# A change to a kernel

A Trainium2 kernel in raw Bass. Each change is traced through the code before it is run; then its result is given, and at the end why.

## The inputs

From the reference program:

~~~python
D_MODEL = 1024
BATCH = 1
SEQ = 256
DEPTH = 2
HEAD_DIM = 64
RWKV_DIM = 3 * D_MODEL // 8
CONV_DIM = D_MODEL // 4
ATTN_DIM = D_MODEL - RWKV_DIM - CONV_DIM
RWKV_HEADS = RWKV_DIM // HEAD_DIM
CONV_GROUPS = CONV_DIM // HEAD_DIM
ATTN_HEADS = ATTN_DIM // HEAD_DIM
DECAY_LORA = 32
ICLR_LORA = 32
VRES_LORA = 16
GATE_LORA = 64
RWKV_IN = 3 * RWKV_DIM + DECAY_LORA + ICLR_LORA + GATE_LORA
CONV_IN = 3 * CONV_DIM
ATTN_IN = 3 * ATTN_DIM
N_IN = RWKV_IN + CONV_IN + ATTN_IN
CONV_WIDTH = 3
DILATED_PATTERNS = ((128, 1), (512, 4), (2048, 16))
ATTN_BLOCK = 128
DIL_SPAN = ATTN_BLOCK * 16
ROPE_THETA = 10000.0
D_FF = 3584
N_EXPERTS = 8
TOP_K = 2
MOE_BLOCK = 128
N_DENSE = (DEPTH + 1) // 2
N_MOE = DEPTH // 2
NORM_EPS = 1e-6
GN_EPS = 64e-5
kernel_name = 'hybrid_rwkv7_shortconv_dilatedattn_moe'
~~~

The reference program's inputs, by name, type and shape:

~~~text
x: float32 [1, 256, 1024]
mix_norm: float32 [2, 1024]
w_in: float32 [2, 1024, 3200]
tshift_mu: float32 [2, 1280]
vres_w_in: float32 [1, 1024, 16]
vres_mu: float32 [1, 16]
vres_v0: float32 [1, 384]
vres_v2: float32 [1, 16, 384]
decay_w0: float32 [2, 384]
decay_w2: float32 [2, 32, 384]
iclr_a0: float32 [2, 384]
iclr_a2: float32 [2, 32, 384]
gate_g2: float32 [2, 64, 384]
k_k: float32 [2, 384]
k_a: float32 [2, 384]
r_k: float32 [2, 6, 64]
ln_x_w: float32 [2, 384]
ln_x_b: float32 [2, 384]
conv_w: float32 [2, 3, 256]
conv_out_norm: float32 [2, 4, 64]
q_norm: float32 [2, 64]
k_norm: float32 [2, 64]
attn_out_norm: float32 [2, 6, 64]
w_o: float32 [2, 1024, 1024]
ffn_norm: float32 [2, 1024]
dense_wg: float32 [1, 1024, 3584]
dense_wu: float32 [1, 1024, 3584]
dense_wd: float32 [1, 3584, 1024]
router: float32 [1, 1024, 8]
moe_wg: float32 [1, 8, 1024, 3584]
moe_wu: float32 [1, 8, 1024, 3584]
moe_wd: float32 [1, 8, 3584, 1024]
~~~

## The kernel

This version passes the check below. Parts that the changes do not touch are left out, as marked.

~~~python
from contextlib import ExitStack
import numpy as np
import concourse.bass as bass
from concourse import mybir
F32 = mybir.dt.float32
F32R = mybir.dt.float32r
I32 = mybir.dt.int32
U32 = mybir.dt.uint32
U8 = mybir.dt.uint8
ALU = mybir.AluOpType
ACT = mybir.ActivationFunctionType
AX = mybir.AxisListType
P = 128
D = 1024
T = 256
L = 2
KT = D // P
RW = 384
NRT = RW // P
HEADS = 6
# ... lines 21 to 23 left out
NE = 8
C = 64
NC = T // C
CW = 512
NJ = F // CW
HALF = KT * CW // 2
SLOTS = 6
FIRST_OVER = 4
# ... lines 32 to 43 left out
N_CONST = _at
# ... lines 45 to 51 left out
N_PARAM = _at
def constant_tables():
# ... lines 54 to 80 left out
    bias = np.where(seen > 0, np.log(np.maximum(seen, 1)), -1e30)
# ... lines 82 to 93 left out
    masks = np.zeros((P, 2, 6, C), np.float32)
    for lev in range(6):
        b = 1 << lev
        near = in_chunk // (2 * b) == col // (2 * b)
        masks[:, 0, lev] = near & (in_chunk // b % 2 == 1) & (col // b % 2 == 0)
        masks[:, 1, lev] = near & (in_chunk // b % 2 == 0) & (col // b % 2 == 1)
    return c, masks.reshape(P, -1)
def decoder_trunk(nc, x, consts, masks, params, lora, vres_v2, w_in, vres_w, w_o, dense_wg, dense_wu, dense_wd,
                  router, gains, moe_wg, moe_wu, moe_wd, h_rows, out):
    with ExitStack() as ctx:
        def sem(name):
            return ctx.enter_context(nc.semaphore(name))
        ring = ctx.enter_context(nc.sbuf_tensor("ring", [P, SLOTS, HALF], F32))
        ARENA = 26100
        arena = ctx.enter_context(nc.sbuf_tensor("arena", [P, ARENA], F32))
        mask8 = ctx.enter_context(nc.sbuf_tensor("mask8", [P, 12 * C], U8))
# ... lines 110 to 121 left out
        psum = ctx.enter_context(nc.psum_tensor("bank", [P, 8, 512], F32))
        bank = [psum[:, b, :] for b in range(8)]
# ... lines 124 to 135 left out
        cst = keep.take(N_CONST)
        prm = keep.take(L * N_PARAM)
        lora_w = keep.take(L * RW).rearrange("p (l n) -> p l n", l=L)
        v2w = keep.take(RW)
        vres_wt = keep.take(KT * 16).rearrange("p (k n) -> p k n", k=KT)
        router_w = keep.take(KT * NE).rearrange("p (k n) -> p k n", k=KT)
        xT = keep.take(KT * T).rearrange("p (k t) -> p k t", k=KT)
        hT = keep.take(KT * T).rearrange("p (k t) -> p k t", k=KT)
# ... lines 144 to 149 stand in the diff
        v_att = keep.take(2 * RW).rearrange("p (b n) -> p b n", b=2)
        v_first = keep.take(NRT * T).rearrange("p (i t) -> p i t", i=NRT)
# ... lines 152 to 171 left out
        over = Region(ring[:, FIRST_OVER:SLOTS, :].rearrange("p s n -> p (s n)"), (SLOTS - FIRST_OVER) * HALF)
# ... lines 173 to 185 left out
        tok_k = hT.rearrange("p k t -> p (k t)")[:, 0:2 * RW]
# ... lines 187 to 189 left out
        x_slots = moe.take(D)
        yg = moe.take(D)
# ... lines 192 to 198 left out
        x_tok = moe.take(2 * D).rearrange("p (b d) -> p b d", b=2)
        h_tok = moe.take(2 * D).rearrange("p (b d) -> p b d", b=2)
        gain_rows = spare[:, 0:D]
# ... lines 202 to 205 left out
        mask_in = sq_qk.rearrange("p k t -> p (k t)")[:, 0:12 * C]
# ... lines 207 to 210 left out
        def const(name, rows=P):
            at, n = CONST_COLS[name]
            return cst[0:rows, at:at + n]
        def param(l, name, i=0):
            at = l * N_PARAM + PARAM_COLS[name][0] + i
            return prm[:, at:at + 1]
# ... lines 217 to 239 left out
        ident = const("ident")
        ones = const("ones")
        selin = const("selin").rearrange("p (t m) -> p t m", t=6)
        selout = const("selout", SEL_ROWS).rearrange("p (t m) -> p t m", t=6)
        lmask = mask8[:, :].rearrange("p (a l m) -> p a l m", a=2, l=6)
        eye = const("eye")
        x_in = sem("x_in")
        ident_in = sem("ident_in")
        consts_in = sem("consts_in")
        inputs_in = sem("inputs_in")
        ring_in = [sem(f"ring_in{s}") for s in range(SLOTS)]
        hi_ready = sem("hi_ready")
        lo_ready = sem("lo_ready")
# ... lines 253 to 258 stand in the diff
        rt_ready = sem("rt_ready")
        eps_set = sem("eps_set")
# ... lines 261 to 267 left out
        mask_set = sem("mask_set")
        rn_ready = sem("rn_ready")
        h_ready = sem("h_ready")
# ... lines 271 to 345 left out
        x_ffn = sem("x_ffn")
# ... lines 347 to 428 left out
        for l in range(L):
# ... lines 430 to 437 left out
                stream += [("o", l, ch, hf, (wo_done, 4 * l + 2 * (ch + 1))) for hf in range(2)]
            if l == 0:
# ... lines 440 to 446 stand in the diff
            filled[at_slot] += 1
            slot_of.append(at_slot)
            count_of.append(16 * filled[at_slot])
            before.append(user[at_slot])
            user[at_slot] = n
            at_slot = (at_slot + 1) % SLOTS
# ... lines 453 to 455 left out
        FILLS = PER_E // SLOTS
        assert PER_E % SLOTS == 0
        e_slot = [(at_slot + i) % SLOTS for i in range(PER_E)]
        PIECES_E = 2 * PER_E
        e_count = [16 * (filled[e_slot[i]] + i // SLOTS + 1) for i in range(PER_E)]
        e_before = [user[e_slot[i]] for i in range(SLOTS)]
# ... lines 462 to 465 left out
            return ring[:, slot, :].rearrange("p (i c) -> p i c", i=2)
        SUM_BANKS = (7, 5, 3, 5)
# ... lines 468 to 483 stand in the diff
                    return sp.dma_start(half_rows(slot), w[r0:r0 + 2 * P, :].rearrange("(i p) n -> p i n", p=P))
                lo, hi = CW * j, min(CW * (j + 1), w.shape[1])
                rows = w[hf * 4 * P:(hf + 1) * 4 * P, lo:hi]
                return sp.dma_start(half_cols(slot)[:, :, 0:hi - lo], rows.rearrange("(k p) n -> p k n", p=P))
            def mixers_done(l):
                sp.wait_ge(y_out, l + 1)
                sp.wait_ge(att_out, NRT * (l + 1))
            for n, (kind, l, j, hf, _) in enumerate(stream):
                slot = slot_of[n]
                if before[n] is not None:
                    sp.wait_ge(*stream[before[n]][4])
                    if stream[before[n]][0] == "in" and kind != "in" and slot >= FIRST_OVER:
# ... lines 496 to 501 stand in the diff
                fetch(kind, e_slot[i], w[e], j, hf).then_inc(ring_in[e_slot[i]], 16)
            AHEAD = EXPERT.index(("d", 0, 0)) + 1
            def moe_pass(p):
                base = MOE0 // 2 + p * NE * PER_E
                for i in range(SLOTS):
                    if p:
                        sp.wait_ge(lo_ready, 2 * (base + i - SLOTS + 1))
                    else:
                        sp.wait_ge(*stream[e_before[i]][4])
                        if e_slot[i] >= FIRST_OVER:
                            mixers_done(L - 1)
                    load_expert(0, i)
                for i in range(SLOTS, AHEAD):
                    sp.wait_ge(lo_ready, 2 * (base + i - SLOTS + 1))
                    load_expert(0, i)
                with sp.Fori(0, NE - 1) as e:
                    done = e * PIECES_E + 2 * base
                    for i in range(AHEAD, PER_E + AHEAD):
                        sp.wait_ge(lo_ready, done + 2 * (i - SLOTS + 1))
                        load_expert(e + i // PER_E, i % PER_E)
                for i in range(AHEAD, PER_E):
                    sp.wait_ge(lo_ready, 2 * (base + (NE - 1) * PER_E + i - SLOTS + 1))
                    load_expert(NE - 1, i)
            moe_pass(0)
            sp.wait_ge(flag_ready, 1)
            over_full = sp.value_load(flag[0:1, 0:1])
            with sp.If(over_full > 0):
                moe_pass(1)
        @block.gpsimd
        def _(pool):
# ... lines 532 to 536 left out
            def convolution(l):
# ... lines 538 to 540 left out
                for i in range(2):
                    last = pool.tensor_scalar(cy[:, i, :], cu[:, i, :], param(l, "conv_w", 4 + i), None, ALU.mult)
                then(last)
                for back in (1, 2):
                    for i in range(2):
                        then(pool.tensor_scalar(conv_tmp[:, back:T], cu[:, i, 0:T - back],
                                                param(l, "conv_w", 2 * (2 - back) + i), None, ALU.mult))
                        then(pool.tensor_tensor(cy[:, i, back:T], cy[:, i, back:T], conv_tmp[:, back:T], ALU.add))
# ... lines 549 to 555 stand in the diff
                pool.tensor_copy(by_six(invT), spread(eye, 2 * HEADS)).then_inc(inv_init, 1)
                for n, mask in ((1, "strict"), (2, "incl")):
# ... lines 558 to 590 left out
                moe_pass(1)
        @block.tensor
# ... lines 593 to 615 stand in the diff
                if k == KT - 1:
                    last.then_inc(ss_ready, 1)
            def spread_rms(n):
                pe.wait_ge(ms_ready, n + 1)
                for b in range(2):
                    last = mm(bank[SUM_BANKS[n]][:, T + b * P:T + (b + 1) * P], rms[:, b:b + 1].to_broadcast([P, P]), ident)
                last.then_inc(rn_ready, 1)
            def norm(n):
                for k in range(KT):
                    sum_squares(n, k)
                spread_rms(n)
# ... lines 627 to 639 left out
            def project(l, place, kind, n, first, final, u):
# ... lines 641 to 651 left out
                for k in range(KT):
# ... lines 653 to 657 left out
                    elif kind == "cm":
                        c0 = n % 4 * P
                        last = mm(b[:, 0:T], w[:, c0:c0 + P], hT[:, k, :], k == 0, k == KT - 1)
                    elif kind == "vres":
                        last = mm(b[0:16, 0:T], vres_wt[:, k, :], hT[:, k, :], k == 0, k == KT - 1)
                    else:
                        last = mm(b[:, 0:P], hT[:, k, n * P:(n + 1) * P], w[:, 0:P], k == 0, k == KT - 1)
# ... lines 665 to 926 left out
            def turn_probs(l, h):
# ... lines 928 to 931 left out
                for b in range(3):
                    last = pe.transpose(bank[3][:, b * P:(b + 1) * P], probs[a % 2][:, b * P:(b + 1) * P], ident)
# ... lines 934 to 941 left out
            def turn_rows(i):
                pe.wait_ge(wo_added, 4 * (L - 1) + i + 1)
                for k in (2 * i, 2 * i + 1):
                    for b in range(2):
                        last = pe.transpose(bank[ROWS_BANKS[k // 4][b]][:, k % 4 * P:(k % 4 + 1) * P],
                                            xT[:, k, b * P:(b + 1) * P], ident)
# ... lines 948 to 950 left out
                for k in ((), range(4), (4, 5), (6, 7))[i]:
                    for b in range(2):
                        last = pe.matmul(bank[1][:, b * NE:(b + 1) * NE], xT[:, k, b * P:(b + 1) * P], router_w[:, k, :],
# ... lines 954 to 956 left out
            def turn_output(l):
                pe.wait_ge(on_ready, l + 1)
                pe.wait_ge(o_ready, HEADS * l + HEADS)
                for i in range(NRT):
                    for b in range(2):
                        at = i % 2 * T + b * P
                        last = pe.transpose(bank[(4, 3)[i // 2]][:, at:at + P],
                                            o_tok[:, b, 2 * i:2 * i + 2, :].rearrange("p h d -> p (h d)"), ident)
# ... lines 965 to 972 stand in the diff
                    for i in range(6):
                        last = mm(bank[5 + i // 2][:, i % 2 * T:i % 2 * T + T], const("rot"), pT[:, 16 + i, :])
                    last.then_inc(rot_done, 1)
                def lora_wa():
                    pe.wait_ge(rope_ready, l + 1)
                    pe.wait_ge(lora_act, l + 1)
                    pe.wait_ge(inputs_in, 16 * N_INPUTS)
# ... lines 980 to 989 left out
                for u, unit in enumerate(us):
                    ch = CHUNKS[unit[0]]
                    at = unit[1:3]
                    if ch in TOGETHER:
                        if unit[3]:
                            project_together(l, ch, [v[1:3] for v in us if v[0] == unit[0]], u, HOOKS.get(ch, {}))
# ... lines 996 to 1001 stand in the diff
                        pe.wait_ge(lora_kept, LORA0[l] + LORAS[l])
                        pe.wait_ge(hs_sq, l + 1)
# ... lines 1004 to 1026 left out
                if l == 0:
                    spread_rms(1)
# ... lines 1029 to 1070 left out
            def moe_pass(p):
# ... lines 1072 to 1096 left out
                def column_chunk(kind, j, at1):
# ... lines 1098 to 1100 left out
                    for q in range(4):
                        pe.wait_ge(lo_ready, at1 * PIECES_E + (MOE0 + 4 * place_of[(kind, j)] + q + 1))
                        for i in range(2):
                            k = 2 * q + i
                            ks, cs = slice(k * P, (k + 1) * P), slice(i * CW, (i + 1) * CW)
# ... lines 1106 to 1108 left out
                def turn(j, at1):
# ... lines 1110 to 1112 left out
                    for i in range(4):
                        last_ = pe.transpose(bank[6][:, i * P:(i + 1) * P], act_b[j % 2][:, i * P:(i + 1) * P],
                                             ident)
                    last_.then_inc(at_done, 1)
                def down(j, at1):
                    pe.wait_ge(at_low, at1 * NJ + (j + 1))
                    for q in range(4):
                        pe.wait_ge(lo_ready, at1 * PIECES_E + (MOE0 + 4 * place_of[("d", j)] + q + 1))
                        for hf in range(2):
                            ks, cs = slice(q * P, (q + 1) * P), slice(hf * CW, (hf + 1) * CW)
                            last_ = three(bank[4 + hf][:, :], at_hi[:, j % 2, ks], at_lo[:, j % 2, ks],
# ... lines 1124 to 1160 left out
        def _(act):
            steps = [0]
            def then(ins):
                steps[0] += 1
                ins.then_inc(act_step, 1)
# ... lines 1166 to 1181 stand in the diff
                for q in pieces:
                    n = halves[("in", l, ch, q // 2)]
                    if q % 2 == 0:
                        act.wait_ge(ring_in[slot_of[n]], count_of[n])
                    act.wait_ge(pc_free, IN0[l, ch] + q + 1)
                    copy(w_hi[:, q, :], ring[:, slot_of[n], q % 2 * PIECE:(q % 2 + 1) * PIECE]).then_inc(hi_ready, 1)
            def keep_rows(hf):
                act.wait_ge(pe_turned, hf + 1)
                for b in range(2):
                    copy(x_tok[:, b, 512 * hf:512 * (hf + 1)], bank[ROWS_BANKS[hf][b]][:, :]).then_inc(act_turned, 1)
            def norm(n, ready, between=None, then_keep=None):
                done, base, tiles = ready
                if n == 2:
                    between(range(0, 3))
                for i in range(KT // tiles):
                    act.wait_ge(done, base + i + 1)
                    ks = slice(tiles * i, tiles * (i + 1))
# ... lines 1199 to 1215 stand in the diff
            def keep_unit(l, kind, n):
                u = [v[1:3] for v in units(l)].index((kind, n))
                act.wait_ge(unit_done, SINGLE0[l] + [v[1:3] for v in singles(l)].index((kind, n)) + 1)
                b = bank[bank_place(l, u)[0]]
                if kind == "cm":
                    ins = copy(pT[:, n, :], b[:, 0:T])
                elif kind == "vres":
                    ins = copy(pv[0:16, :], b[0:16, 0:T])
                else:
                    ins = copy(v_att[:, n, 2 * P:3 * P], b[:, 0:P])
                ins.then_inc(unit_kept, 1)
            def keep_pair(l, ch, kind, n):
# ... lines 1228 to 1230 left out
                copy(pT[:, n:n + 2, :] if kind == "cm" else v_att[:, 0:2, 0:2 * P], b).then_inc(unit_kept, 2)
            def keep_lora(l, n, o, banks, func, bias):
                act.wait_ge(lora_done, LORA0[l] + n + 1)
                for i in range(NRT):
                    src = bank[banks[i // 2]][:, i % 2 * T:i % 2 * T + T]
                    if bias:
                        last = act.activation(o[:, i, :], src, func, bias=param(l, bias, i))
                    else:
                        last = copy(o[:, i, :], src)
                last.then_inc(lora_kept, 1)
            def recurrence(l):
                def keep_tok(n, o, b):
                    act.wait_ge(tok_done, 8 * l + n + 1)
                    copy(o, bank[b][:, 0:RW]).then_inc(tok_kept, 1)
                def keep_raw(n, b0):
                    act.wait_ge(gram_done, 6 * l + (4, 6)[n])
                    for e in range(2):
                        last = copy(half(gram[1 + n], e), bank[b0 + e][:, 0:QUAD])
# ... lines 1249 to 1254 left out
                for lev in range(1, 6):
                    if lev >= 2:
                        keep_probs(l, lev - 2)
                    for e in range(2):
                        act.wait_ge(lt_done, 10 * l + 2 * (lev - 1) + e + 1)
                        copy(half(lt, e), bank[e][:, 0:QUAD]).then_inc(lt_kept, 1)
# ... lines 1261 to 1270 left out
                for u in range(2):
                    act.wait_ge(lv_done, 2 * l + u + 1)
                    copy(lv[:, u * RW:(u + 1) * RW], bank[u][:, 0:RW]).then_inc(lv_kept, 1)
# ... lines 1274 to 1277 left out
                copy(p1[C:P, 0:RW], bank[4][C:P, 0:RW]).then_inc(p1_kept, 1)
                act.wait_ge(p1_done, 2 * l + 2)
                copy(p1[:, RW:2 * RW], bank[5][:, 0:RW]).then_inc(p1_kept, 1)
# ... lines 1281 to 1292 left out
                act.activation(conv_rms, conv_rms, ACT.Sqrt).then_inc(conv_root, 1)
# ... lines 1294 to 1296 left out
                act.activation(small[:, 96:108], small[:, 96:108], ACT.Sqrt, bias=eps, scale=1.0 / HD).then_inc(on_root, 1)
                keep_cross(3)
                act.wait_ge(bonus_ready, l + 1)
                for i in range(NRT):
                    last = act.activation(bonus[:, i, :], bonus[:, i, :], ACT.Identity, bias=param(l, "ln_b", i))
                last.then_inc(bonus_biased, 1)
                act.wait_ge(ot_done, l + 1)
                for i in range(NRT):
                    act.activation(pT[:, 16 + i, :], bank[(4, 3)[i // 2]][:, i % 2 * T:i % 2 * T + T], ACT.Identity,
                                   scale=param(l, "out_g", i)).then_inc(att_out, 1)
                act.wait_ge(gn_var, l + 1)
                act.activation(small[:, 64:76], small[:, 64:76], ACT.Sqrt, bias=gn_eps, scale=1.0 / HD).then_inc(gn_root, 1)
            def output_squares(l, h):
                act.wait_ge(o_ready, HEADS * l + h + 1)
                for b in range(2):
                    last = act.activation(o_sq[:, b, h, :], o_tok[:, b, h, :], ACT.Square,
                                          accum_out=small[:, 96 + b * HEADS + h:97 + b * HEADS + h])
                last.then_inc(o_squared, 1)
            def exponentials(l, h):
                a = HEADS * l + h
                act.wait_ge(mx_ready, a + 1)
                for b, cols in enumerate((slice(0, P), slice(P, 3 * P))):
                    pr = probs[a % 2][:, cols]
                    at_ = 2 * (a % 2) + b
                    last = act.activation(pr, pr, ACT.Exp, bias=small[:, 80 + at_:81 + at_],
                                          accum_out=small[:, 84 + at_:85 + at_])
                last.then_inc(ex_done, 1)
            def keep_probs(l, h):
                act.wait_ge(tp_done, HEADS * l + h + 1)
                copy(probs_t, bank[3][:, 0:3 * P]).then_inc(tp_kept, 1)
            def dense_split(kind, j, pieces=range(4)):
                for q in pieces:
# ... lines 1329 to 1332 left out
                    copy(w_hi[:, q, :], ring[:, slot_of[n], q % 2 * PIECE:(q % 2 + 1) * PIECE]).then_inc(
                        hi_ready, 1)
            def split(kind, j, at1, pieces=range(4)):
                for q in pieces:
# ... lines 1337 to 1339 left out
                        act.wait_ge(ring_in[e_slot[h]], at1 * (16 * FILLS) + e_count[h])
                    act.wait_ge(pc_free, at1 * PIECES_E + (MOE0 + c + 1))
# ... lines 1342 to 1349 stand in the diff
                split_in(l, 5, range(3, 4))
                split_in(l, 2, range(0, 3))
                keep_pair(l, 5, "cm", 20)
                act.wait_ge(unit_kept, kept(l, "cm", 21))
                act.wait_ge(mask_set, 1)
                act.activation(sq_qk, pT[:, 16:22, :], ACT.Square).then_inc(qk_sq, 1)
                keep_pair(l, 5, "va", 0)
                split_in(l, 2, range(3, 4))
# ... lines 1358 to 1362 left out
                split_in(l, 0, range(0, 3))
                keep_pair(l, 2, "cm", 8)
                keep_pair(l, 2, "cm", 10)
                act.wait_ge(lora_ready, l + 1)
                act.activation(lora_in[0:32, :], lora_in[0:32, :], ACT.Tanh)
# ... lines 1368 to 1374 stand in the diff
                keep_pair(l, 0, "cm", 0)
                keep_pair(l, 0, "cm", 2)
# ... lines 1377 to 1379 left out
                for kind, n in [("cm", n) for n in (4, 5, 6, 7, 12, 13, 14, 15)]:
                    keep_unit(l, kind, n)
                    if (kind, n) == ("cm", 5):
                        act.wait_ge(cs_ready, l + 1)
                        then(act.activation(inv_w.rearrange("p i (c t) -> p i c t", c=NC), w65[:, :, :, 1:C + 1],
                                            ACT.Exp, scale=DECAY))
                        act.activation(w65, w65, ACT.Exp, scale=-DECAY).then_inc(w_ready, 1)
# ... lines 1387 to 1392 left out
                norm(2 * l + 1, (wo_added, 4 * l, 2), lambda pieces: split("g", 0, 0, pieces) if l else dense_split("g", 0, pieces),
                     (lambda: keep_rows(0)) if l else None)
                if l == 0:
                    high_h(1)
                if l == 0:
# ... lines 1398 to 1404 left out
                    def dense_high(j):
# ... lines 1406 to 1409 left out
                        copy(da_parts(j)[0], dense_act).then_inc(da_high, 1)
# ... lines 1411 to 1423 left out
            def write_rows():
# ... lines 1425 to 1427 left out
                act.dma_start(out.rearrange("(b p) d -> p b d", p=P), x_tok).then_inc(out_set, 16)
            def moe_pass(p):
                def gathered(at1):
                    for f in range(2):
                        act.wait_ge(ga_done, at1 * 2 + (f + 1))
                        copy(xg_hi[:, f * CW:(f + 1) * CW], bank[1 + 2 * f][:, :]).then_inc(ga_kept, 1)
# ... lines 1434 to 1438 left out
                def turned(j, at1):
                    act.wait_ge(at_done, at1 * NJ + (j + 1))
                    copy(at_hi[:, j % 2, :], bank[6][:, :]).then_inc(at_kept, 1)
                def expert(e, at1, last_one):
# ... lines 1443 to 1457 left out
                    for hf in range(2):
                        act.activation(yg[:, hf * 512:(hf + 1) * 512], bank[4 + hf][:, :], ACT.Identity,
                                       scale=gate_e).then_inc(yg_kept, 1)
# ... lines 1461 to 1480 left out
        def _(dve):
# ... lines 1482 to 1487 left out
            TS = dve.tensor_scalar
            STT = dve.scalar_tensor_tensor
            def split_in(l, ch, pieces=range(4)):
                for q in pieces:
                    n = halves[("in", l, ch, q // 2)]
                    dve.wait_ge(hi_ready, IN0[l, ch] + q + 1)
                    TT(w_lo[:, q, :], ring[:, slot_of[n], q % 2 * PIECE:(q % 2 + 1) * PIECE],
                       w_hi[:, q, :].bitcast(F32), ALU.subtract).then_inc(lo_ready, 1)
            def h_low_part(n, k):
                dve.wait_ge(h_high, KT * n + k + 1)
# ... lines 1498 to 1505 stand in the diff
                dve.reciprocal(rms, rms).then_inc(ms_ready, 1)
                dve.wait_ge(rn_ready, n + 1)
                for k in range(KT):
# ... lines 1509 to 1523 stand in the diff
                then(TS(t_[0:rows, :, 0:1], p_[0:rows, :, 0:1], -1.0, None, ALU.mult))
                then(TT(t_[0:rows, :, 1:T], p_[0:rows, :, 0:T - 1], p_[0:rows, :, 1:T], ALU.subtract))
                for i in range(n):
                    o = p_[0:rows, i, :] if o_ is None else o_
                    ins = STT(o, t_[0:rows, i, :], mu(i)[0:rows, :], p_[0:rows, i, :], ALU.mult, ALU.add)
                return ins
            def head_factor(n, b, first, second, ops):
                dve.wait_ge(hs_sum, n + 1)
                then(TS(head_rn[0:SEL_ROWS, :], bank[b][0:SEL_ROWS, 0:T], first, second, *ops))
                dve.reciprocal(head_rn[0:SEL_ROWS, :], head_rn[0:SEL_ROWS, :]).then_inc(hs_rec, 1)
            def recurrence(l):
# ... lines 1535 to 1566 left out
                for q in range(2):
                    TS(ta_t.rearrange("p i (u q t) -> p u i q t", u=2, q=2)[:, :, :, q, :],
# ... lines 1569 to 1600 left out
                dve.reciprocal(conv_rms, conv_rms).then_inc(conv_ready, 1)
# ... lines 1602 to 1617 left out
                then(TS(mean, mean, 1.0 / HD, None, ALU.mult))
# ... lines 1619 to 1623 left out
                then(dve.reciprocal(var, var))
# ... lines 1625 to 1627 left out
                for i in range(NRT):
                    last = STT(pT[:, i, :], bank[4 + i // 2][:, i % 2 * T:(i % 2 + 1) * T], param(l, "ln_w", i),
# ... lines 1630 to 1633 left out
            def largest_score(l, h):
                a = HEADS * l + h
                pr = probs[a % 2]
                nmax = small[:, 80 + 2 * (a % 2):82 + 2 * (a % 2)]
# ... lines 1638 to 1640 left out
                if h == HEADS - 1:
                    TS(conv_rms, bank[2][:, 3 * P:3 * P + 8], 1.0 / HD, NORM_EPS, ALU.mult, ALU.add).then_inc(conv_kept, 1)
                STT(pr, bank[2][:, 0:3 * P], HD ** -0.5, const("bias"), ALU.mult, ALU.add).then_inc(sc_read, 1)
# ... lines 1644 to 1646 left out
                TS(nmax, nmax, -1.0, None, ALU.mult).then_inc(mx_ready, 1)
            def keep_output(l, h):
# ... lines 1649 to 1651 left out
                then(dve.reciprocal(small[:, 88 + at_:90 + at_], small[:, 84 + at_:86 + at_]))
                dve.wait_ge(pv_done, a + 1)
                for b in range(2):
                    last = TS(o_tok[:, b, h, :], bank[3][:, 384 + b * HD:384 + (b + 1) * HD],
                              small[:, 88 + at_ + b:89 + at_ + b], None, ALU.mult)
                last.then_inc(o_ready, 1)
                dve.wait_ge(o_ready, a + 1)
            out_ss = small[:, 96:108]
            o12 = o_tok.rearrange("p b h d -> p (b h) d")
            def dense_split(kind, j, pieces=range(4)):
                for q in pieces:
# ... lines 1663 to 1666 left out
            def split(kind, j, at1, pieces=range(4)):
                for q in pieces:
                    c = 4 * place_of[(kind, j)] + q
                    dve.wait_ge(hi_ready, at1 * PIECES_E + (MOE0 + c + 1))
                    raw = ring[:, e_slot[c // 2], c % 2 * PIECE:(c % 2 + 1) * PIECE]
# ... lines 1672 to 1686 stand in the diff
                split_in(l, 0, range(0, 1))
                dve.wait_ge(hs_bc, 2 * l + 1)
                for i in range(6):
                    last = STT(pT[:, 16 + i, :], pT[:, 16 + i, :], param(l, "q_g" if i < 3 else "k_g"),
                               bank[5 + i // 2][:, i % 2 * T:i % 2 * T + T], ALU.mult, ALU.mult)
                last.then_inc(hs_used, 1)
                split_in(l, 0, range(1, 3))
                dve.wait_ge(unit_kept, kept(l, "cm", 9))
                shift(l, pT[:, 9:10, :], lambda i: param(l, "mu", 9), tmp1, lora_in).then_inc(lora_ready, 1)
                dve.wait_ge(lora_ready, l + 1)
                if l:
                    dve.wait_ge(unit_kept, kept(l, "vres", 0))
                    pv3 = pv.rearrange("p (a t) -> p a t", a=1)
                    shift(l, pv3, lambda i: param(l, "vres_mu"), tmp1, None, 16).then_inc(vres_shifted, 1)
# ... lines 1701 to 1708 left out
                split_in(l, 0, range(3, 4))
                split_in(l, 1)
                dve.wait_ge(unit_kept, kept(l, "cm", 2))
                then(shift(l, rT, lambda i: param(l, "mu", i), tmp1))
# ... lines 1713 to 1720 left out
                then(shift(l, kT, lambda i: param(l, "mu", 3 + i), tmp1))
                for i in range(NRT):
                    last = TS(kk[:, i, :], kT[:, i, :], param(l, "k_k", i), None, ALU.mult)
# ... lines 1724 to 1726 left out
                for i in range(NRT):
                    last = TS(tmp2[:, i, :], a_gate[:, i, :], 1.0, param(l, "k_a", i), ALU.subtract, ALU.mult)
                then(last)
                for i in range(NRT):
                    last = STT(kT[:, i, :], tmp2[:, i, :], 1.0, kT[:, i, :], ALU.add, ALU.mult)
                then(last)
                for i in range(NRT):
                    last = STT(tmp2[:, i, :], rT[:, i, :], param(l, "r_k", i), kT[:, i, :], ALU.mult, ALU.mult)
# ... lines 1735 to 1741 left out
                then(TS(head_rn[0:SEL_ROWS, :], bank[4][0:SEL_ROWS, 0:T], 1e-24, None, ALU.max))
                dve.reciprocal(head_rn[0:SEL_ROWS, :], head_rn[0:SEL_ROWS, :]).then_inc(hs_rec, 1)
# ... lines 1744 to 1766 left out
                for j in range(4):
# ... lines 1768 to 1771 left out
                    if j < 2:
                        pieces = range(2 * j, 2 * j + 2)
# ... lines 1774 to 1778 left out
                if l == 0:
# ... lines 1780 to 1807 left out
                    for i in range(4):
                        TT(xT[:, 2 * i:2 * i + 2, :], xT[:, 2 * i:2 * i + 2, :],
                           bank[4 + i][:, :].rearrange("p (k t) -> p k t", k=2), ALU.add).then_inc(x_ffn, 1)
                    dve.wait_ge(x_ffn, 4)
# ... lines 1812 to 1833 left out
            dve.wait_ge(rt_ready, 4)
            then(dve.reciprocal(rms, rms))
            TT(e2, e2, rms, ALU.mult).then_inc(route_act, 1)
# ... lines 1837 to 1857 left out
            TS(flag[:, :], cmax, float(P), None, ALU.is_gt).then_inc(flag_ready, 1)
# ... lines 1859 to 1938 left out
def kernel(**inputs):
# ... lines 1940 to 1949 left out
    params = np.concatenate([
# ... lines 1951 to 1955 left out
    consts, masks = constant_tables()
    arrays = {
# ... lines 1958 to 1962 left out
        "router": a["router"][0], "gains": np.tile(a["ffn_norm"][L - 1], (P, 1)), "moe_wg": a["moe_wg"][0], "moe_wu": a["moe_wu"][0], "moe_wd": a["moe_wd"][0],
# ... lines 1964 to 1975 left out
~~~

## The check

Each version is built for the chip and then run in the instruction-level simulator with its race detector on. The run must end, and the outputs must be finite and agree with the reference within bounds. A version can fail by a data race, a semaphore race, a deadlock, NaN or inf, wrong values, a read of memory that it has not written, or a refusal by the build. The simulator fills memory that was never written with NaN and refuses most reads of bytes that still belong to an earlier tile. The race detector takes semaphore waits and drains, with what follows from them, as order. Queue order serves between TensorE's matmuls and transposes, except in the row-tile case below; on another engine it does not order a compute instruction's write after an earlier compute instruction's read, whatever the distance. It also counts as data races, when nothing orders them, two engines on one PSUM bank and 32-partition quadrant, reads included; two matmuls from different row tiles of one tiling mode into one bank and quadrant; and two Pool instructions in which different Q7 cores both read or both write the same 16 partitions, the cores being counted from each operand's start partition. A wait on an engine's compute instruction covers its earlier compute instructions. Most reads of SBUF or PSUM bytes last written under another tensor's name are refused, padding included.

## Change 1, to the kernel above

~~~diff
--- before.py
+++ after.py
@@ -144,6 +144,7 @@
         small = keep.take(320)
         rms, eps, gn_eps = small[:, 300:302], small[:, 302:303], small[:, 303:304]
         conv_rms = small[:, 304:312]
+        x_sums, root_of = small[:, 312:314], small[:, 314:315]
         top_gap = small[:, 160:162]
         phase = keep.at
         pT = keep.take(22 * T).rearrange("p (k t) -> p k t", k=22)
@@ -253,6 +254,8 @@
         pc_free = sem("pc_free")
         x_turned = sem("x_turned")
         x_kept = sem("x_kept")
+        x_left = sem("x_left")
+        params_in = sem("params_in")
         sq_ready = sem("sq_ready")
         ss_ready = sem("ss_ready")
         ms_ready = sem("ms_ready")
@@ -440,7 +443,7 @@
                 for place, (kind, j) in enumerate(ORDER):
                     stream += [(kind, l, j, hf, (lo_ready, DENSE0 + 4 * place + 2 * hf + 2)) for hf in range(2)]
         slot_of, count_of, before = [], [], []
-        filled, user, at_slot = [0] * SLOTS, [None] * SLOTS, 0
+        filled, user, at_slot = [0] * SLOTS, [None] * SLOTS, FIRST_OVER
         for n, item in enumerate(stream):
             if item[0] == "o" and stream[n - 1][0] == "in":
                 at_slot = 0
@@ -468,16 +471,17 @@
         WO_BANKS = (0, 1, 6, 7)
         TURN_AT = 2
         ROWS_BANKS = ((2, 3), (4, 0))
+        TURN_BANKS = (2, 3, 4, 5)
         N_INPUTS = 5
         RWKV = range(0, NRT)
         y_tiles = [0, 1, 2, 10, 11, 16, 17, 18]
         block = ctx.enter_context(nc.Block())
         @block.sync
         def _(sp):
-            sp.dma_start(x_tok, x.rearrange("(b p) d -> p b d", p=P)).then_inc(x_in, 16)
+            sp.dma_start(x_tok[:, 0, :], x[0:P, :]).then_inc(x_in, 16)
             sp.dma_start(cst[:, 0:2 * P], consts[:, 0:2 * P]).then_inc(ident_in, 16)
-            sp.dma_start(cst[:, 2 * P:N_CONST], consts[:, 2 * P:N_CONST]).then_inc(consts_in, 16)
-            sp.dma_start(prm, params).then_inc(consts_in, 16)
+            sp.dma_start(x_tok[:, 1, :], x[P:2 * P, :]).then_inc(x_in, 16)
+            sp.dma_start(prm, params).then_inc(params_in, 16)
             def fetch(kind, slot, w, j, hf):
                 if kind == "d":
                     r0 = CW * j + hf * 2 * P
@@ -496,6 +500,14 @@
                         mixers_done(l)
                 w = {"in": w_in[l], "o": w_o[l], "g": dense_wg[0], "u": dense_wu[0], "d": dense_wd[0]}[kind]
                 fetch(kind, slot, w, j, hf).then_inc(ring_in[slot], 16)
+                if n == 1:
+                    sp.dma_start(cst[:, 2 * P:N_CONST], consts[:, 2 * P:N_CONST]).then_inc(consts_in, 16)
+                if n == 3:
+                    sp.dma_start(mask_in, masks).then_inc(inputs_in, 16)
+                    sp.dma_start(lora_w, lora.rearrange("l p n -> p l n")).then_inc(inputs_in, 16)
+                    sp.dma_start(v2w[0:16, :], vres_v2).then_inc(inputs_in, 16)
+                    sp.dma_start(vres_wt, vres_w.rearrange("(k p) n -> p k n", p=P)).then_inc(inputs_in, 16)
+                    sp.dma_start(router_w, router.rearrange("(k p) n -> p k n", p=P)).then_inc(inputs_in, 16)
             def load_expert(e, i):
                 kind, j, hf = EXPERT[i]
                 w = {"g": moe_wg, "u": moe_wu, "d": moe_wd}[kind]
@@ -549,7 +561,8 @@
                 then(pool.tensor_tensor(cy, cy, cb, ALU.mult))
                 pool.tensor_tensor(cu, cy, cy, ALU.mult).then_inc(conv_squared, 1)
             pool.wait_ge(ident_in, 16)
-            pool.wait_ge(consts_in, 32)
+            pool.wait_ge(params_in, 16)
+            pool.wait_ge(consts_in, 16)
             for l in range(L):
                 pool.wait_ge(unit_done, SINGLE0[l] + SINGLE[l])
                 pool.tensor_copy(by_six(inv), spread(eye, 2 * HEADS)).then_inc(inv_init, 1)
@@ -593,23 +606,24 @@
         def _(pe):
             def mm(out_, lhsT, rhs, start=True, stop=True):
                 return pe.matmul(out_, lhsT, rhs, start=start, stop=stop)
-            pe.wait_ge(x_in, 16)
             pe.wait_ge(ident_in, 16)
-            for i in range(4):
-                for k in range(2):
-                    for b in range(2):
+            for b in range(2):
+                pe.wait_ge(x_in, 16 * b + 16)
+                for i in range(4):
+                    for k in range(2):
                         c0 = k * T + b * P
-                        last = pe.transpose(bank[i][:, c0:c0 + P], x_tok[:, b, (2 * i + k) * P:(2 * i + k + 1) * P],
-                                            ident)
+                        last = pe.transpose(bank[TURN_BANKS[i]][:, c0:c0 + P],
+                                            x_tok[:, b, (2 * i + k) * P:(2 * i + k + 1) * P], ident)
                         if i == k == b == 0:
                             last.then_inc(pc_free, PIECES)
-                last.then_inc(x_turned, 1)
+                    if b:
+                        last.then_inc(x_turned, 1)
             def three(out_, a_hi, a_lo, b_hi, b_lo, first, final, **kw):
                 pe.matmul(out_, a_hi, b_hi, start=first, stop=False, **kw)
                 pe.matmul(out_, a_hi, b_lo, start=False, stop=False, **kw)
                 return pe.matmul(out_, a_lo, b_hi, start=False, stop=final, **kw)
             def sum_squares(n, k):
-                pe.wait_ge(sq_ready, KT * n + k + 1)
+                pe.wait_ge(sq_ready, KT * (n - 1) + k + 1)
                 for b in range(2):
                     last = pe.matmul(bank[SUM_BANKS[n]][:, b:b + 1], hT[:, k, b * P:(b + 1) * P], ones[:, 0:1],
                                      start=k == b == 0, stop=k == KT - 1, skip_group_check=True)
@@ -965,8 +979,7 @@
                 last.then_inc(ot_done, 1)
             for l in range(L):
                 if l == 0:
-                    norm(0)
-                    pe.wait_ge(consts_in, 32)
+                    spread_rms(0)
                 us = units(l)
                 def turn_heads():
                     pe.wait_ge(hs_used, 2 * l + 1)
@@ -996,6 +1009,7 @@
                         continue
                     project(l, *unit, u)
                     if ch == 6 and unit[4]:
+                        pe.wait_ge(consts_in, 16)
                         pe.wait_ge(qk_sq, l + 1)
                         head_sum(2 * l, [sq_qk[:, i, :] for i in range(6)], 4)
                     if at == ("cm", 7):
@@ -1166,16 +1180,8 @@
                 act.wait_ge(act_step, steps[0])
             def copy(o, i, **kw):
                 return act.activation(o, i, ACT.Copy, **kw)
-            act.dma_start(mask_in, masks).then_inc(inputs_in, 16)
-            act.dma_start(lora_w, lora.rearrange("l p n -> p l n")).then_inc(inputs_in, 16)
-            act.dma_start(v2w[0:16, :], vres_v2).then_inc(inputs_in, 16)
-            act.dma_start(vres_wt, vres_w.rearrange("(k p) n -> p k n", p=P)).then_inc(inputs_in, 16)
-            act.dma_start(router_w, router.rearrange("(k p) n -> p k n", p=P)).then_inc(inputs_in, 16)
-            for i in range(4):
-                act.wait_ge(x_turned, i + 1)
-                copy(xT[:, 2 * i:2 * i + 2, :].rearrange("p k t -> p (k t)"), bank[i][:, :]).then_inc(x_kept, 1)
-            def high_h(n):
-                for k in range(KT):
+            def high_h(n, ks=range(KT)):
+                for k in ks:
                     act.wait_ge(h_ready, KT * n + k + 1)
                     copy(h_hi[:, k, :], hT[:, k, :]).then_inc(h_high, 1)
             def split_in(l, ch, pieces=range(4)):
@@ -1199,17 +1205,32 @@
                     act.activation(hT[:, ks, :], xT[:, ks, :], ACT.Square).then_inc(sq_ready, tiles)
                     if n % 2 and i < 2:
                         between(range(2 * i, 2 * i + 2))
-                if n == 0:
-                    between(range(0, 2))
                 if n == 2:
                     between(range(3, 4))
                 if then_keep:
                     then_keep()
                 act.wait_ge(ss_ready, n + 1)
+                act.activation(rms, bank[SUM_BANKS[n]][:, 0:2], ACT.Sqrt, bias=eps, scale=1.0 / D).then_inc(rt_ready, 1)
+            def first_norm():
                 act.wait_ge(eps_set, 1)
-                act.activation(rms, bank[SUM_BANKS[n]][:, 0:2], ACT.Sqrt, bias=eps, scale=1.0 / D).then_inc(rt_ready, 1)
-                if n == 0:
-                    between(range(2, 4))
+                act.activation(root_of, eps, ACT.Sqrt)
+                scratch = hT.rearrange("p (b k) t -> p b (k t)", b=2)
+                for b in range(2):
+                    act.wait_ge(x_in, 16 * b + 16)
+                    last = act.activation(scratch[:, b, :], x_tok[:, b, :], ACT.Square, accum_out=x_sums[:, b:b + 1])
+                last.then_inc(ss_ready, 1)
+                act.wait_ge(ss_ready, 1)
+                act.activation(rms, x_sums, ACT.Sqrt, bias=eps, scale=1.0 / D).then_inc(rt_ready, 1)
+                split_in(0, 4, range(0, 1))
+                for i in range(2, 4):
+                    act.wait_ge(x_turned, i + 1)
+                    copy(xT[:, 2 * i:2 * i + 2, :].rearrange("p k t -> p (k t)"),
+                         bank[TURN_BANKS[i]][:, :]).then_inc(x_left, 1)
+                split_in(0, 4, range(1, 2))
+                high_h(0, range(0, 4))
+                split_in(0, 4, range(2, 3))
+                high_h(0, range(4, 8))
+                split_in(0, 4, range(3, 4))
             def root(n):
                 act.wait_ge(hs_rec, n + 1)
                 act.activation(head_rn[0:SEL_ROWS, :], head_rn[0:SEL_ROWS, :], ACT.Sqrt).then_inc(hs_root, 1)
@@ -1342,8 +1363,11 @@
                     raw = ring[:, e_slot[h], c % 2 * PIECE:(c % 2 + 1) * PIECE]
                     copy(w_hi[:, q, :], raw).then_inc(hi_ready, 1)
             for l in range(L):
-                norm(2 * l, (x_ffn, 0, 2) if l else (x_kept, 0, 2), lambda pieces: split_in(l, 4, pieces))
-                high_h(2 * l)
+                if l:
+                    norm(2, (x_ffn, 0, 2), lambda pieces: split_in(1, 4, pieces))
+                    high_h(2)
+                else:
+                    first_norm()
                 split_in(l, 5, range(0, 3))
                 keep_pair(l, 4, "cm", 16)
                 keep_pair(l, 4, "cm", 18)
@@ -1368,7 +1392,7 @@
                 act.activation(lora_in[64:128, :], lora_in[64:128, :], ACT.Sigmoid).then_inc(lora_act, 1)
                 split_in(l, 0, range(3, 4))
                 split_in(l, 1, range(0, 1))
-                act.wait_ge(consts_in, 32)
+                act.wait_ge(params_in, 16)
                 keep_lora(l, 0, sig_w, (4, 5), ACT.Sigmoid, "w0")
                 keep_lora(l, 1, a_gate, (6, 7), ACT.Sigmoid, "a0")
                 split_in(l, 1, range(1, 4))
@@ -1498,8 +1522,6 @@
                 TT(h_lo[:, k, :], hT[:, k, :], h_hi[:, k, :].bitcast(F32), ALU.subtract).then_inc(h_low, 1)
             def norm(n, l, gain):
                 rn = bank[SUM_BANKS[n]][:, T:2 * T]
-                if n == 0:
-                    split_in(l, 4, range(0, 2))
                 if n == 2:
                     split_in(l, 4, range(3, 4))
                 dve.wait_ge(rt_ready, n + 1)
@@ -1509,15 +1531,32 @@
                     STT(hT[:, k, :], xT[:, k, :], param(l, gain, k), rn, ALU.mult, ALU.mult).then_inc(h_ready, 1)
                     if k:
                         h_low_part(n, k - 1)
-                    if n == 0 and k == 4:
-                        split_in(l, 4, range(2, 3))
                 h_low_part(n, KT - 1)
-                if n == 0:
-                    split_in(l, 4, range(3, 4))
-                if n == 0:
-                    dve.wait_ge(inputs_in, 16 * N_INPUTS)
-                    dve.tensor_copy(mask8[:, :], mask_in).then_inc(mask_set, 1)
                 dve.wait_ge(h_ready, KT * (n + 1))
+            def first_norm():
+                def keep_x(i):
+                    dve.wait_ge(x_turned, i + 1)
+                    TS(xT[:, 2 * i:2 * i + 2, :].rearrange("p k t -> p (k t)"), bank[TURN_BANKS[i]][:, :], 1.0, None,
+                       ALU.mult).then_inc(x_kept, 1)
+                keep_x(0)
+                dve.wait_ge(rt_ready, 1)
+                dve.reciprocal(rms, rms).then_inc(ms_ready, 1)
+                keep_x(1)
+                split_in(0, 4, range(0, 1))
+                dve.wait_ge(rn_ready, 1)
+                dve.wait_ge(x_kept, 2)
+                for k in range(KT):
+                    if k == 4:
+                        dve.wait_ge(x_left, 2)
+                    STT(hT[:, k, :], xT[:, k, :], param(0, "mix_norm", k), bank[SUM_BANKS[0]][:, T:2 * T], ALU.mult,
+                        ALU.mult).then_inc(h_ready, 1)
+                    if k:
+                        h_low_part(0, k - 1)
+                    if k in (2, 6):
+                        split_in(0, 4, range(k // 4 + 1, k // 4 + 2))
+                h_low_part(0, KT - 1)
+                split_in(0, 4, range(3, 4))
+                dve.wait_ge(h_ready, KT)
             def shift(l, p_, mu, t_, o_=None, rows=P):
                 n = p_.shape[1]
                 t_ = t_[:, 0:n, :]
@@ -1672,15 +1711,21 @@
                     TT(w_lo[:, q, :], raw, w_hi[:, q, :].bitcast(F32), ALU.subtract).then_inc(lo_ready, 1)
             dve.memset(gn_eps, GN_EPS)
             dve.memset(eps, NORM_EPS).then_inc(eps_set, 1)
-            dve.wait_ge(ident_in, 16)
-            dve.wait_ge(consts_in, 32)
+            dve.wait_ge(params_in, 16)
             for l in range(L):
-                norm(2 * l, l, "mix_norm")
+                if l:
+                    norm(2, l, "mix_norm")
+                else:
+                    first_norm()
                 rT, kT, vT = pT[:, 0:3, :], pT[:, 3:6, :], pT[:, 6:9, :]
                 if l:
                     gain0 = N_PARAM * l + PARAM_COLS["ffn_norm"][0]
                     TT(router_w, router_w, stretch(prm[:, gain0:gain0 + KT], NE), ALU.mult).then_inc(router_set, 1)
                 split_in(l, 5)
+                if l == 0:
+                    dve.wait_ge(inputs_in, 16 * N_INPUTS)
+                    dve.tensor_copy(mask8[:, :], mask_in).then_inc(mask_set, 1)
+                    dve.wait_ge(consts_in, 16)
                 split_in(l, 2, range(0, 3))
                 head_factor(2 * l, 4, 1.0 / HD, NORM_EPS, (ALU.mult, ALU.add))
                 split_in(l, 2, range(3, 4))
~~~

### Trace

1. Hunks in order.
   - `small` gains `x_sums` (cols 312:314) and `root_of` (314).
   - New semaphores `x_left` and `params_in`.
   - The ring's first slot moves from 0 to `FIRST_OVER` = 4.
   - `TURN_BANKS` is (2,3,4,5).
   - SP splits the x load into two DMAs, both on `x_in`, with the ident load between them. `prm` moves to `params_in`, consts issue after fetch n=1, and the five inputs after n=3.
   - Pool's waits are renamed to match.
   - PE transposes loop b outermost, and `sum_squares` counts from n-1.
   - PE calls `spread_rms(0)` in place of `norm(0)`, and its consts wait moves to the first head sum.
   - ACT loses its DMAs and x copies and gains `first_norm`. Its consts wait becomes `params_in`.
   - DVE gains `first_norm`, and its mask copy and consts wait move later.

2. Space in `small`: `take(320)`, and the new columns end at 315. `conv_rms` ends at 312, so nothing overlaps. `x_sums` is written by `accum_out` before `act.activation(rms, x_sums, ...)` reads it, behind `act.wait_ge(ss_ready, 1)`. `root_of` is only written, from `eps`, which `act.wait_ge(eps_set, 1)` covers.

3. Ring start. N_IN = 1280+768+1152 = 3200, hence 7 chunks and 14 halves. From slot 4 they go 4,5,0,1,2,3,4,5,0,1,2,3,4,5. Do the last halves in slots 4 and 5 collide with `over` tiles? Layer 1 gives a comparison in the printed construction. Output halves start at 0 and take 4 slots; dense has 21 chunks, 42 halves, a multiple of 6, so layer 1's input already starts at slot 4. Layer 0 now has the same placement, and the first "o" again lands at slot 0. The first refill, n=6, waits through `sp.wait_ge(*stream[before[n]][4])`. The lines that place the mixers' tiles in `over` are left out, so no fault can be drawn there.

4. The x load. SP issues:
   - `sp.dma_start(x_tok[:, 0, :], x[0:P, :]).then_inc(x_in, 16)`
   - the ident load on its own semaphore
   - `sp.dma_start(x_tok[:, 1, :], x[P:2 * P, :]).then_inc(x_in, 16)`

   There is no SP wait among the three, so both x loads can be in flight, and the final count is 32. PE at b=0 runs `pe.wait_ge(x_in, 16 * b + 16)`, that is, ≥16, then transposes `x_tok[:, 0, ...]`. ACT at b=0 waits ≥16 too, then squares `x_tok[:, 0, :]`.

   Which increments can make 16? The Trainium skill's DMA page says that each SDMA engine posts its own +1, that completion is not FIFO per issuing engine, and that two in-flight DMAs sharing a semaphore can satisfy an intermediate wait before the first has fully landed. With 128 partitions each load uses k=16. For example, 15 increments from the first load and one from the second make 16 while one engine's partitions of block 0 are absent.

   Does being on the same SP queue help? The same page says that it does not order completion. Does the ident wait help? Of PE and ACT only PE waits for it, so it does nothing for ACT's wait. At b=1 the wait is for 32, the full total, which is sound.

   The b=0 wait on ACT can therefore be met by different increments.

5. The other shared DMA semaphores. `inputs_in` is awaited at 16*5 = 80, its total. `consts_in` now totals 16 and every changed wait asks for 16. `params_in` has one DMA. `ring_in` is one per slot, and refills wait for consumption. Only `x_in` has an intermediate threshold with two unordered producers.

6. Transposes and PSUM. The first transpose adds PIECES to `pc_free`. With b=1, each i signals `x_turned` once its bank is complete. DVE drains banks 2 and 3 (`keep_x(0)`, `keep_x(1)`), ACT banks 4 and 5, each after `x_turned`. PE meanwhile writes other banks. The RMS broadcast goes to bank 7, outside this set. A projection needs h parts; `high_h` follows ACT's two copies in one stream, and DVE's `h_ready` follows `dve.wait_ge(x_kept, 2)`. These chains put the bank reads before the h values exist.

7. First norm values and counts. ACT's scratch squares land in hT: [P,2,1024], matching x's blocks. `ss_ready` 1 comes from ACT. PE's later increment for n=1 makes 2, and it follows through `rt_ready` and the h chain. For n=1, `KT * (n - 1) + k + 1` starts at 1, which agrees with `sq_ready` no longer being raised for n=0. DVE overwrites hT only after `rt_ready` 1, which ACT raises after waiting on its squares.

8. Deadlock check. ACT: split 0, copies i=2,3, split 1, high 0..3, split 2, high 4..7, split 3. DVE: keep 0, reciprocal, keep 1, split 0, then k=0. At k=1 it needs high 1, which needs `h_ready` 1, already raised. At k=2, split 1 is already produced by ACT. At k=4 it waits `x_left` 2, which ACT raised earlier. At k=5 it needs high 5, which needs `h_ready` 5, raised at k=4. At k=6, split 2 precedes high 4 on ACT. The last is split 3 on both. No cycle appears.

9. Moved waits. `mix_norm` is read after DVE's `params_in`. ACT's `keep_lora` bias follows `act.wait_ge(params_in, 16)`. PE's `selin` use follows `pe.wait_ge(consts_in, 16)`; `rot` comes after that head sum. DVE drops its ident wait, but `x_turned` descends from PE's ident wait. The mask copy waits for 80 and raises `mask_set`, which ACT awaits before writing `sq_qk`, the same bytes as `mask_in`. All five moved loads keep their waits.

10. Weighing. The arithmetic and event graph otherwise hold in printed lines. The ambiguity in `x_in` is met first, at the opening ACT square. Stale or NaN data in x would follow only on an unlucky completion order, whereas the ambiguous wait exists on every schedule and is what a semaphore race check looks for. The forecast is a semaphore race on `x_in`; the remaining doubt is whether the detector credits DMAs from one queue with order.

Verdict before the run: it fails with a semaphore race (chance of passing: 24 in 100).

### Result

The version failed with a semaphore race.

~~~text
SemaphoreRace: Activation (I-9710) waits for semaphore $100 x_in >= 16, which can be met by SP (I-52) (incremented it to 16) and also by SP (I-54) (incremented it to 32): on hardware the wait may pass after either.
~~~

## Trying a fix

Step 4 found it: Activation's I-9710 is the b=0 wait of `first_norm`, `x_in >= 16`; SP's I-52 and I-54 are the two halves of x. Each half needs its own semaphore, awaited at 16 by both PE and ACT, which keeps the split load.

~~~diff
--- before.py
+++ after.py
@@ -245,5 +245,5 @@
         lmask = mask8[:, :].rearrange("p (a l m) -> p a l m", a=2, l=6)
         eye = const("eye")
-        x_in = sem("x_in")
+        x_in = [sem(f"x_in{b}") for b in range(2)]
         ident_in = sem("ident_in")
         consts_in = sem("consts_in")
@@ -479,7 +479,7 @@
         @block.sync
         def _(sp):
-            sp.dma_start(x_tok[:, 0, :], x[0:P, :]).then_inc(x_in, 16)
+            sp.dma_start(x_tok[:, 0, :], x[0:P, :]).then_inc(x_in[0], 16)
             sp.dma_start(cst[:, 0:2 * P], consts[:, 0:2 * P]).then_inc(ident_in, 16)
-            sp.dma_start(x_tok[:, 1, :], x[P:2 * P, :]).then_inc(x_in, 16)
+            sp.dma_start(x_tok[:, 1, :], x[P:2 * P, :]).then_inc(x_in[1], 16)
             sp.dma_start(prm, params).then_inc(params_in, 16)
             def fetch(kind, slot, w, j, hf):
@@ -609,5 +609,5 @@
             pe.wait_ge(ident_in, 16)
             for b in range(2):
-                pe.wait_ge(x_in, 16 * b + 16)
+                pe.wait_ge(x_in[b], 16)
                 for i in range(4):
                     for k in range(2):
@@ -1217,5 +1217,5 @@
                 scratch = hT.rearrange("p (b k) t -> p b (k t)", b=2)
                 for b in range(2):
-                    act.wait_ge(x_in, 16 * b + 16)
+                    act.wait_ge(x_in[b], 16)
                     last = act.activation(scratch[:, b, :], x_tok[:, b, :], ACT.Square, accum_out=x_sums[:, b:b + 1])
                 last.then_inc(ss_ready, 1)
~~~

Each x semaphore now has one producer of 16, and every printed wait asks for that full total, so no other increment can satisfy it. Order between the engines stays as traced. The patch adds one semaphore, with no change of space. Remaining risks are a left-out use of `x_in`, and a fault in the moved ring start, PSUM banks or constant waits that the first error hid. A pass is more likely than not. Chance of passing: 83 in 100.

The patched version passed the check.

The run confirms that one semaphore per load removes the reported race and that the check finds no second fault behind it; the patched version was not run on a chip. The patch cures the fault: each b=0 wait is now tied to the load of the block read next. It adds no order between the loads and keeps their overlap, giving up one more semaphore. The PE and ACT hunks were not tested apart.

## Why change 1 failed

A wait for at least a count is safe from an increment it did not count when that increment is ordered after the wait, or after the increments that it counted; the second x load is ordered after neither. The Trainium skill's DMA page gives the reason on hardware: engines finish independently. Before the change one DMA carried all of x, so 16 was its full total. By the skill page a chip could be harmed too, since block 0 could be squared with partitions not yet landed; not run there.

The trace in hindsight. The forecast was right, and steps 4 and 10 decided it. Step 3 left the mixers' first writes to `over` open because the lines that place those tiles are left out. The patched version keeps the slot change and passed, so the check found no fault there. The doubt in step 10 is settled for the case at hand: one queue does not order the second x load's increments after the first's for the detector. PE's b=0 wait, which the message does not mention, has the same form but stands behind the ident wait; it was changed with ACT's. The last sentence of step 6 is too wide: DVE waits for `x_left` only at k=4, and for ACT's first high part only at k=1, after writing its second tile, so the first two tiles of `hT` may be written before ACT has read banks 4 and 5. The high parts, which ACT makes after its copies, and what is made from them come later; no fault follows.

To carry over. When one DMA is split into several on the same semaphore, check every wait for less than the new total: unless the waiting engine already knows from earlier waits that the loads it counts have landed, or another load's increments are ordered after that wait, or after the increments that it counts, they can meet it. A load that is awaited separately then needs such knowledge, such an order or a semaphore of its own.
